# A change to a kernel

A Trainium2 kernel in raw Bass. Each change is traced through the code before it is run; then its result is given, and at the end why.

## The inputs

From the reference program:

~~~python
D_MODEL = 1024
BATCH = 1
SEQ = 2048
DEPTH = 2
DEC_BATCH = 8
DEC_SEQ = 4
PAST_LEN = 2048
PAGE_SIZE = 128
MIX_WIDTH = D_MODEL
RWKV_WIDTH = MIX_WIDTH // 2
RWKV_HEAD_DIM = 64
RWKV_HEADS = RWKV_WIDTH // RWKV_HEAD_DIM
DECAY_RANK = 64
ICLR_RANK = 64
DIFF_WIDTH = MIX_WIDTH - RWKV_WIDTH
DIFF_HEAD_DIM = 64
DIFF_K_DIM = 2 * DIFF_HEAD_DIM
DIFF_V_DIM = 2 * DIFF_HEAD_DIM
DIFF_HEADS = DIFF_WIDTH // DIFF_V_DIM
DIFF_QK = DIFF_HEADS * DIFF_K_DIM
SHIFT_COLS = 3 * RWKV_WIDTH + DECAY_RANK + ICLR_RANK
IN_COLS = SHIFT_COLS + RWKV_WIDTH + 2 * DIFF_QK + DIFF_WIDTH + DIFF_WIDTH
Q_BLOCK = 128
RMS_EPS = 1e-6
SUBLN_EPS = 1e-5
GN_EPS = 64e-5
kernel_name = "hymba_rwkv7_diffattn_step"
~~~

The reference program's inputs, by name, type and shape:

~~~text
x_prompt: float32 [1, 2048, 1024]
x_sample: float32 [8, 4, 1024]
cache_k: float32 [2, 160, 128, 4, 128]
cache_v: float32 [2, 160, 128, 4, 128]
page_table: int32 [8, 16]
state_rwkv: float32 [2, 8, 8, 64, 64]
state_shift: float32 [2, 8, 1664]
norm_w: float32 [2, 1024]
w_in: float32 [2, 1024, 4224]
shift_mu: float32 [2, 1664]
decay_w0: float32 [2, 512]
decay_lora_b: float32 [2, 64, 512]
iclr_a0: float32 [2, 512]
iclr_lora_b: float32 [2, 64, 512]
key_k: float32 [2, 512]
key_a: float32 [2, 512]
bonus_r_k: float32 [2, 8, 64]
lnx_w: float32 [2, 512]
lnx_b: float32 [2, 512]
lam_q1: float32 [2, 64]
lam_k1: float32 [2, 64]
lam_q2: float32 [2, 64]
lam_k2: float32 [2, 64]
subln_w: float32 [2, 128]
w_out: float32 [2, 1024, 1024]
final_norm_w: float32 [1024]
~~~

## The kernel

This version passes the check below. Parts that the changes do not touch are left out, as marked.

~~~python
import math
from contextlib import ExitStack
import concourse.bass as bass
from concourse import mybir
from concourse.alu_op_type import AluOpType as ALU
ACT = mybir.ActivationFunctionType
AX = mybir.AxisListType
F32 = mybir.dt.float32
F32R = mybir.dt.float32r
I32 = mybir.dt.int32
P = 128
ARENA = 49000
D = 1024
KT = D // P
SEQ = 2048
NS = 32
TOK = SEQ + NS
DEPTH = 2
COLS = 4224
CB = COLS // P
NT = SEQ // P
GRP = 512
# ... lines 23 to 26 left out
CH = 64
NC = GRP // CH
C_LINKS = 2 * 16 + 2 * 16 + 5
LEVELS = (2, 4, 8, 16, 32)
DECAY = math.exp(-0.5)
HEADS = 4
SUBLN_EPS = 1e-5
ORDER = [t for i in range(NT // 2) for t in (i, NT - 1 - i)]
BLOCKS = [i // 4 + 1 for i in ORDER]
FIRST = [sum(BLOCKS[:i]) for i in range(NT + 1)]
# ... lines 37 to 40 left out
class Mark:
    def __init__(self, sem, per, unit=1, credit=0):
        self.sem, self.per, self.unit, self.credit, self.j = sem, per, unit, credit, 0
    def inc(self, ins):
        ins.then_inc(self.sem, self.unit)
        self.j += 1
    def link(self, eng, n, ins):
        self.inc(ins)
        self.wait(eng, n, self.j)
    def wait(self, eng, n, j):
        assert 0 < j <= self.per
        eng.wait_ge(self.sem, (n * self.per + j + self.credit) * self.unit)
        if eng is Mark.pe and not isinstance(n, int):
            eng.sem_inc(Mark.tick, 1)
# ... lines 55 to 57 left out
    def wait_ge(self, eng, n, j):
        if isinstance(n, int) and n == 0:
            return
        eng.wait_ge(self.sem, ((n - 1) * self.per + j) * self.unit)
# ... lines 62 to 69 left out
    def end(self, eng, l, k, leader=False):
# ... lines 71 to 84 left out
def build(nc, ins, outs):
# ... lines 86 to 89 left out
    with ctx:
# ... lines 91 to 105 left out
        bank = [psum[:, i, :] for i in range(8)]
        ident = sb("ident", [P, P])
# ... lines 108 to 129 left out
        xt, ht = cv(2, D), cv(2, D)
        sqj, st = cv(D), cv(8)
# ... lines 132 to 136 left out
        a_xs = [sem("a_x0"), sem("a_x1")]
        a_ssq, a_var, a_rstd, a_h, a_tr, a_ev, a_nw = [sem("a_" + n) for n in ("ssq", "var", "rstd", "h", "tr", "ev", "nw")]
# ... lines 139 to 146 left out
        B_bd, K_bd, R_bd = cv(NC, P), cv(NC, P), cv(2, NC, P)
        SMB, SMK = cv(NC, 2, P), cv(NC, 2, P)
        A_tok, Bh_tok, Kh_tok = cv(NC, P), cv(NC, P), cv(NC, P)
        bd_zero = arena[:, bd0:cv.at]
        prm, dpr, lwp = cv(4, 16), cv(4, 8), cv(4, 2, P)
        raw, rawl, gate, lin = cv(3, GRP + 1), cv(GRP + 1), cv(GRP), cv(GRP)
        cop, xk, xr = cv(4, GRP), cv(GRP), cv(GRP)
        ld, ta, L = cv(GRP), cv(GRP), cv(GRP)
        E, Ei = cv(2, NC, CH + 1), cv(GRP)
        kkr, kks, rn, kkn, kf, bb, rkb = [cv(GRP) for _ in range(7)]
        bv, sg = cv(2, GRP), cv(2, GRP)
        RAV, BKh, kst = cv(NC, 3, CH), cv(NC, 2, CH), cv(2, GRP)
        X, XT, Yl = cv(NC, P), cv(NC, P), cv(NC, P)
        V_tok, MV, Uv, U, WT = cv(NC, CH), cv(NC, CH), cv(NC, CH), cv(NC, CH), cv(NC, P)
        Z = cv(4, 2, CH)
        yc, ysq, ysb, mix = cv(GRP), cv(GRP), cv(GRP), cv(GRP)
        fst = cv(4, NC)
        mS, mR, mX1, mL, ones_b = cv(P), cv(GRP), cv(P), cv(len(LEVELS), P), cv(P)
        r_sems = []
        def mark(name, per, unit=1, credit=0):
            m = Mark(psem("r_" + name), per, unit, credit)
            r_sems.append(m.sem)
            return m
        NL = len(LEVELS)
# ... lines 171 to 181 stand in the diff
        x0t, xx, xt_ok = mark("xt_first", 4), mark("x_added", 2 * NL), mark("xt_copied", 2 * NL)
        avE, bkE = mark("av_out", 1), mark("bk_out", 1)
        yP, yD, xP, tP = mark("y_made", 2 * NL), mark("y_masked", 2 * NL), mark("x_made", 2 * NL), mark("x_turned", 2 * NL)
        mvP, mvA, wtP, wtA, uvP, uvA = [mark(n, 1) for n in ("mv_made", "mv_out", "wt_made", "wt_out", "uv_made", "uv_out")]
        uP, uD, zP, zD, yAll = mark("u_made", NC), mark("u_summed", NC), mark("z_made", NC), mark("z_new", NC), mark("y_all", 1)
        F_SUM, F_NEG, F_YC, F_VAR, F_REC, F_YN, F_Y2, F_MIX = range(1, 9)
        fD, fA, fP = mark("post_vector", 8), mark("post_scalar", 4), mark("post_tensor", 1)
        FA_SQ, FA_RT, FA_C0, FA_C1 = range(1, 5)
        hs = lambda h: slice(64 * h, 64 * h + 64)
        c8 = lambda v: v.rearrange("p (c t) -> p c t", c=NC)
        c4b = lambda g: bank[g].rearrange("p (c t) -> p c t", c=4)
        gq = lambda g: slice(4 * g, 4 * g + 4)
# ... lines 194 to 200 left out
        def dyn(start, n):
            return slice(start, start + n) if isinstance(start, int) else bass.ds(start, n)
        def rwkv_sync(sp, l):
            for dst, src in ((mS, "mS"), (mR, "mR"), (mX1, "mX1"), (mL, "mL"), (ones_b, "ones_b")):
                sp.dma_start(dst, ins[src]).then_inc(r_cst, 16)
            sp.dma_start(prm[:, :, :], ins["prm"][bass.ds(l * 4, 4)].rearrange("c p k -> p c k")).then_inc(r_cst, 16)
            sp.dma_start(lwp[:, :, :, :], ins["lorap"][bass.ds(l, 1)].rearrange("l p c a k -> (l p) c a k")).then_inc(r_cst, 16)
            def pair(s_, p_):
                if p_ is None:
                    return
                n, cb, tg = p_
                if cb == 0:
                    free_lora.wait_before(sp, tg)
                    sp.dma_start(rawl[:, :], PT[bass.ds(l * COLS + 12 * P, P), dyn(tg * GRP, GRP + 1)]).then_inc(r_inl, 16)
                free_raw.wait_before(sp, n)
                for j in (1, 0, 2):
                    sp.dma_start(raw[:, j, :], PT[bass.ds(l * COLS + (j * RW + cb * P), P), dyn(tg * GRP, GRP + 1)]).then_inc(r_in, 16)
                pD.wait_ge(sp, n, sD_SG)
# ... lines 219 to 225 stand in the diff
                    act.wait_ge(r_inl, (tg + 1) * 16)
                    lA.inc(act.activation(cop[:, 3, :], rawl[:, 1:GRP + 1], ACT.Copy, scale=dpr[:, 0, 3:4]))
                act.wait_ge(r_in, (n + 1) * 48)
                for j in (1, 0, 2):
                    pA.inc(act.activation(cop[:, j, :], raw[:, j, 1:GRP + 1], ACT.Copy, scale=dpr[:, cb, j:j + 1]))
                if cb == 0:
                    lD.wait(act, tg, 1)
                    lA.inc(act.activation(lin[0:64, :], lin[0:64, :], ACT.Tanh))
                    lA.close()
# ... lines 235 to 248 stand in the diff
                if k == 0:
                    fD.wait(act, n, F_YC)
                    fA.inc(act.activation(ysq[:, :], yc[:, :], ACT.Square))
                elif k == 1:
                    fD.wait(act, n, F_VAR)
                    fA.inc(act.activation(fst[:, 2, :], fst[:, 1, :], ACT.Sqrt, bias=eps_gn[:, :], scale=1.0 / CH))
                elif k == 2:
                    fP.wait(act, n, 1)
                    for h in range(2):
                        fA.inc(act.activation(c8(ysb[hs(h), :]), psum[0:64, 6:8, :].rearrange("p b (c q) -> p (b c) q", c=4)[:, :, hs(h)], ACT.Copy))
                    fA.close()
                elif k == 3:
                    fD.wait(act, n, F_MIX)
                    act.dma_start(MT[cb * P:(cb + 1) * P, dyn(tg * GRP, GRP)], mix[:, :]).then_inc(r_out, 16)
            def pair(s_, p_):
                if p_:
                    prep(p_)
                    n = p_[0]
                    scK.wait(act, n, 1)
                    kcp.inc(act.activation(kst[:, 0, :], bank[2], ACT.Copy))
                    for g in range(2):
                        tP.wait(act, n, g + 1)
                        xt_ok.inc(act.activation(X[:, gq(g), :], c4b(g), ACT.Copy))
                    scK.wait(act, n, 2)
                    kcp.inc(act.activation(kst[:, 1, :], bank[3], ACT.Copy))
                    tAV.wait(act, n, 1)
                    tw4 = psum[:, 4:6, :].rearrange("p b (c q) -> p (b c) q", c=4)
                    act.activation(A_tok[0:64, :, 0:64], tw4[0:64, :, 0:64], ACT.Copy)
                    act.activation(A_tok[64:128, :, 64:128], tw4[0:64, :, 64:128], ACT.Copy)
                    act.activation(V_tok[0:64, :, :], tw4[64:128, :, 0:64], ACT.Copy)
                    avE.inc(act.activation(V_tok[64:128, :, :], tw4[64:128, :, 64:128], ACT.Copy))
# ... lines 280 to 282 left out
                if p_:
                    tBK.wait(act, n, 1)
                    tw6 = psum[:, 6:8, :].rearrange("p b (c q) -> p (b c) q", c=4)
                    act.activation(Bh_tok[0:64, :, 0:64], tw6[0:64, :, 0:64], ACT.Copy)
                    act.activation(Bh_tok[64:128, :, 64:128], tw6[0:64, :, 64:128], ACT.Copy)
                    act.activation(Kh_tok[0:64, :, 0:64], tw6[64:128, :, 0:64], ACT.Copy)
                    bkE.inc(act.activation(Kh_tok[64:128, :, 64:128], tw6[64:128, :, 64:128], ACT.Copy))
                    mvP.wait(act, n, 1)
                    mvA.inc(act.activation(MV[:, :, :], c8(bank[4]), ACT.Copy))
                    for v in range(NL - 1):
                        for g in range(2):
                            tP.wait(act, n, 2 * v + g + 3)
                            xt_ok.inc(act.activation(XT[:, gq(g), :], c4b(g), ACT.Copy))
# ... lines 296 to 298 left out
                    for g in range(2):
                        w_ = act.activation(WT[:, gq(g), :], c4b(g), ACT.Copy)
                    wtA.inc(w_)
                    uvP.wait(act, n, 1)
                    uvA.inc(act.activation(Uv[:, :, :], c8(bank[5]), ACT.Copy))
                    for m in (kcp, xt_ok, avE, bkE, mvA, wtA, uvA):
                        m.close()
                elif s_:
                    post(s_, 2)
                if s_:
                    post(s_, 3)
            units(act, pair)
            for c in range(4):
                act.dma_start(outs["sp"][bass.ds(l * RW + c * P, P), :], Z[:, c, 0, :]).then_inc(r_out, 16)
# ... lines 313 to 319 stand in the diff
                    return
                n, cb, tg = p_
                q = cb % 2
                smK.wait_ge(pool, n, 2)
                pD.wait(pool, n, sD_XK)
                pG.link(pool, n, pool.tensor_tensor(kkr[:, :], xk[:, :], prm[:, cb, 6:7].to_broadcast([P, GRP]), ALU.mult))
                pG.inc(pool.tensor_tensor(kks[:, :], kkr[:, :], kkr[:, :], ALU.mult))
                pA.wait(pool, n, sA_E)
                pG.link(pool, n, pool.tensor_tensor(RAV[:, :, 0, :], c8(xr[:, :]), E[:, q, :, 1:CH + 1], ALU.mult))
                for h in range(2):
                    r_ = pool.tensor_tensor(R_bd[hs(h), q, :, hs(h)], c8(xr[hs(h), :]), E[hs(h), q, :, 1:CH + 1], ALU.mult)
                pG.inc(r_)
                pA.wait(pool, n, sA_EI)
                pD.wait(pool, n, sD_KF2)
                for h in range(2):
                    pG.inc(pool.tensor_tensor(K_bd[hs(h), :, hs(h)], c8(kf[hs(h), :]), c8(Ei[hs(h), :]), ALU.mult))
                pG.wait(pool, n, sG_K1)
                pD.wait(pool, n, sD_B1)
                for h in range(2):
                    pe_ = E[hs(h), q, :, CH:CH + 1].to_broadcast([64, NC, CH])
                    pool.tensor_tensor(BKh[hs(h), :, 0, :], B_bd[hs(h), :, hs(h)], pe_, ALU.mult)
                    b_ = pool.tensor_tensor(BKh[hs(h), :, 1, :], K_bd[hs(h), :, hs(h)], pe_, ALU.mult)
                pG.link(pool, n, b_)
                pD.wait(pool, n, sD_BV)
                pG.link(pool, n, pool.tensor_tensor(bv[:, q, :], bv[:, q, :], prm[:, cb, 10:11].to_broadcast([P, GRP]), ALU.add))
                pG.close()
                for g in range(2):
                    kcp.wait(pool, n, g + 1)
                    for h in range(2):
                        k_ = pool.tensor_tensor(SMK[hs(h), gq(g), :, hs(h)], kst[hs(h), g, :].rearrange("p (c x t) -> p c x t", c=4, x=2),
                                                mS[hs(h), :].rearrange("p (x t) -> p x t", x=2).unsqueeze(1).to_broadcast([64, 4, 2, 64]), ALU.mult)
# ... lines 351 to 353 left out
        def rwkv_vector(dve, l):
            free_raw.grant(dve)
            free_lora.grant(dve)
            dve.sem_inc(r_out, 16)
            dve.wait_ge(r_cst, 16 * 7)
            dve.memset(Z[:, :, :, :], 0.0)
# ... lines 360 to 366 stand in the diff
                def mixed(out, j, mu, prev):
                    pA.wait(dve, n, j)
                    return dve.scalar_tensor_tensor(out, prev, prm[:, cb, mu:mu + 1], cop[:, mu, :], ALU.mult, ALU.add)
                if k == sD_XK:
                    if cb == 0:
                        lA.wait(dve, tg, 1)
                        lD.inc(dve.scalar_tensor_tensor(lin[:, :], rawl[:, 0:GRP], prm[:, 0, 3:4], cop[:, 3, :], ALU.mult, ALU.add))
                        lD.wait(dve, tg, 1)
                        dve.sem_inc(free_lora.sem, 1)
                        lD.close()
                    i_ = mixed(xk[:, :], sA_CK, 1, raw[:, 1, 0:GRP])
                elif k == sD_XR:
                    i_ = mixed(xr[:, :], sA_CR, 0, raw[:, 0, 0:GRP])
                elif k == sD_XV:
# ... lines 381 to 415 stand in the diff
                elif k == sD_BB:
                    i_ = dve.scalar_tensor_tensor(bb[:, :], ta[:, :], 1.0, kkn[:, :], ALU.add, ALU.mult)
                elif k in (sD_B0, sD_B1):
                    h = k - sD_B0
                    pD.wait(dve, n, sD_BB)
                    i_ = dve.scalar_tensor_tensor(B_bd[hs(h), :, hs(h)], c8(bb[hs(h), :]), 0.5, c8(Ei[hs(h), :]), ALU.mult, ALU.mult)
                elif k == sD_BV:
                    pP.wait(dve, n, sP_BO)
                    i_ = dve.tensor_tensor(c8(bv[:, q, :]), c8(bank[7]), RAV[:, :, 2, :], ALU.mult)
                pD.inc(i_)
            def chain(s_, c, half):
# ... lines 427 to 430 left out
                else:
                    zP.wait(dve, n, c + 1)
                    if c:
                        zD.wait(dve, n, c)
                    zD.inc(dve.scalar_tensor_tensor(Z[:, cb, (c + 1) % 2, :], Z[:, cb, c % 2, :], E[:, cb % 2, c, CH:CH + 1],
                                                    bank[1][:, c * CH:(c + 1) * CH], ALU.mult, ALU.add))
            def post(s_, k):
                n, cb, tg = s_
                bc = lambda v: v.unsqueeze(2).to_broadcast([P, NC, CH])
                if k == F_SUM:
                    yAll.wait(dve, n, 1)
                    i_ = dve.tensor_reduce(fst[:, 0, :], c8(bank[3]), AX.X, ALU.add)
                elif k == F_NEG:
                    fD.wait(dve, n, F_SUM)
                    i_ = dve.tensor_scalar(fst[:, 0, :], fst[:, 0, :], 1.0 / CH, None, ALU.mult)
                elif k == F_YC:
                    fD.wait(dve, n, F_NEG)
                    i_ = dve.tensor_tensor(c8(yc[:, :]), c8(bank[3]), bc(fst[:, 0, :]), ALU.subtract)
                elif k == F_VAR:
                    fA.wait(dve, n, FA_SQ)
                    i_ = dve.tensor_reduce(fst[:, 1, :], c8(ysq[:, :]), AX.X, ALU.add)
                elif k == F_REC:
                    fA.wait(dve, n, FA_RT)
                    i_ = dve.reciprocal(fst[:, 3, :], fst[:, 2, :])
                elif k == F_YN:
                    fD.wait(dve, n, F_REC)
                    i_ = dve.tensor_tensor(c8(yc[:, :]), c8(yc[:, :]), bc(fst[:, 3, :]), ALU.mult)
                elif k == F_Y2:
                    fA.wait(dve, n, FA_C1)
                    pG.wait(dve, n, sG_BV)
                    i_ = dve.scalar_tensor_tensor(ysb[:, :], ysb[:, :], prm[:, cb, 9:10], bv[:, cb % 2, :], ALU.mult, ALU.add)
                elif k == F_MIX:
                    fD.wait(dve, n, F_Y2)
                    dve.wait_ge(r_out, (n + 1) * 16)
                    i_ = dve.scalar_tensor_tensor(mix[:, :], sg[:, cb % 2, :], 0.5, ysb[:, :], ALU.mult, ALU.mult)
                fD.inc(i_)
            def pair(s_, p_):
                todo = list(range(1, sD_BV + 1)) if p_ else []
                for c in range(NC if s_ else 0):
                    for half in range(2):
                        chain(s_, c, half)
                        if todo:
                            prep(p_, todo.pop(0))
                for k in todo:
                    prep(p_, k)
# ... lines 476 to 478 left out
                if p_:
                    n = p_[0]
                    for g in range(2):
                        scB.wait(dve, n, g + 1)
                        for h in range(2):
                            i_ = dve.tensor_tensor(SMB[hs(h), gq(g), :, hs(h)], bank[g][hs(h)].rearrange("p (c x t) -> p c x t", c=4, x=2),
                                                   mS[hs(h), :].rearrange("p (x t) -> p x t", x=2).unsqueeze(1).to_broadcast([64, 4, 2, 64]), ALU.mult)
                        smB.inc(i_)
                    wide = lambda m: m.unsqueeze(1).to_broadcast([P, 4, P])
                    for g in range(2):
                        smB.wait(dve, n, g + 1)
                        x0t.link(dve, n, dve.tensor_tensor(XT[:, gq(g), :], SMB[:, gq(g), 1, :], wide(mX1[:, :]), ALU.mult))
                        x0t.inc(dve.tensor_tensor(XT[:, gq(g), :], XT[:, gq(g), :], wide(ident[:, :]), ALU.add))
                    for v in range(NL):
# ... lines 493 to 498 stand in the diff
                            xP.wait(dve, n, 2 * v + g + 1)
                            dst = X if v < NL - 1 else XT
                            if v < NL - 1:
                                xt_ok.wait(dve, n, 2 * v + g + 1) if v == 0 else xx.wait(dve, n, 2 * v - 1 + g)
                            else:
# ... lines 504 to 511 left out
                    for m in (pD, smB, x0t, yD, xx):
                        m.close()
                elif s_:
                    for k in range(F_VAR, F_MIX + 1):
                        post(s_, k)
                if s_:
                    for m in (uD, zD, fD):
                        m.close()
# ... lines 520 to 526 stand in the diff
                    if cb == 0:
                        lA.wait(pe, tg, 2)
                    i_ = pe.matmul(bank[4], lwp[:, cb, 0, :], lin[:, :], start=True, stop=True)
                elif k == sP_ZA:
# ... lines 531 to 537 stand in the diff
                pP.inc(i_)
            def chain(s_, c, half):
                n, cb, tg = s_
                col = slice(c * CH, (c + 1) * CH)
                zc = Z[:, cb, c % 2, :]
                if half == 0:
                    if c:
                        zD.wait(pe, n, c)
# ... lines 546 to 549 left out
                else:
# ... lines 551 to 553 left out
                    if c == NC - 1:
# ... lines 555 to 558 left out
                return mm
            def turn(g, out, src):
                for c in range(4 * g, 4 * g + 4):
                    mm = pe.transpose(out[:, (c - 4 * g) * P:(c - 4 * g + 1) * P], src(c), ident[:, :])
                return mm
            def pair(s_, p_):
# ... lines 565 to 577 stand in the diff
                    if p_:
                        bkE.wait(pe, p_[0], 1)
                    for c in range(NC):
                        mm = pe.transpose(bank[6 + c // 4][0:64, (c % 4) * P:(c % 4 + 1) * P], yc[:, c * CH:(c + 1) * CH], ident[:, :])
                    fP.inc(mm)
                if p_:
                    n = p_[0]
                    pD.wait(pe, n, sD_B1)
                    pG.wait(pe, n, sG_R)
                    for g in range(2):
                        scB.inc(group(g, bank[g], lambda c: B_bd[:, c, :], lambda c: RAV[:, c, 0:2, :]))
                    pG.wait(pe, n, sG_K1)
                    scK.inc(group(0, bank[2], lambda c: K_bd[:, c, :], lambda c: RAV[:, c, 0:2, :]))
                    pA.wait(pe, n, sA_TA)
                    for g in range(2):
                        mm = turn(g, bank[4 + g], lambda c: RAV[:, c, 1:3, :])
                    tAV.inc(mm)
                    for g in range(2):
# ... lines 596 to 600 left out
                    pG.wait(pe, n, sG_BH)
                    pD.wait(pe, n, sD_BV)
# ... lines 603 to 605 left out
                    for v in range(NL):
# ... lines 607 to 609 left out
                        if v == 0:
                            avE.wait(pe, n, 1)
                            smK.wait(pe, n, 2)
                            for c in range(NC):
# ... lines 614 to 633 left out
                    for c in range(NC):
# ... lines 635 to 638 left out
                    for m in (pP, scB, tAV, scK, tBK, yP, xP, mvP, wtP, uvP):
# ... lines 640 to 649 left out
        kT, qz, vT, vtok = cv(SEQ), cv(2, SEQ), cv(SEQ), cv(NT, P)
        cg, csg, cmix = cv(SEQ), cv(SEQ), cv(SEQ)
        S = cv(3, 2, SEQ)
        PT_ = cv(2, NT, P)
        O, osq = cv(NT, P), cv(P)
        mxp, nm, l12, cc_, ssq, fs = cv(2, 2, 8), cv(2, 2), cv(NT, 2), cv(2, 2), cv(NT), cv(NT)
# ... lines 656 to 663 left out
        NB = FIRST[NT]
# ... lines 665 to 669 left out
        mx_ok, ex_ok, cb_ok = cmark("max", NT), cmark("exp", NT), cmark("diff", NT)
        pt_ok, pa_ok = cmark("turned", NB), cmark("turned_out", NB)
        pv_ok, o_ok, on_ok = cmark("pv", NT), cmark("o_out", NT), cmark("o_scaled", 4)
        rt_ok, ot_ok, oe_ok = cmark("root", 1), cmark("o_turned", 4), cmark("head", 4, credit=4)
        gt_ok, sg_ok = cmark("gate_tanh", 1), cmark("gate", 1)
# ... lines 675 to 691 left out
        def attn_scalar(act, l):
            act.wait_ge(c_lam.sem, 1)
            act.activation(lamv[:, 2:4], lamv[:, 0:2], ACT.Exp).then_inc(c_lam.sem, 1)
            with act.Fori(0, HEADS) as h:
                for g in range(4):
                    vt_ok.wait(act, h, g + 1)
                    ve_ok.inc(act.activation(vtok[:, 4 * g:4 * g + 4, :], bank[6 + g % 2].rearrange("p (c t) -> p c t", c=4), ACT.Copy))
                def exp(s_, a):
# ... lines 700 to 703 left out
                    return act.activation(S[:, s_ % 3, a, 0:w], S[:, s_ % 3, a, 0:w], ACT.Exp, bias=nm[:, s_ % 2, a:a + 1], accum_out=l12[:, i, a:a + 1])
                for s_ in range(NT + 2):
                    exps = [0, 1] if 1 <= s_ <= NT else []
                    nb = BLOCKS[s_ - 2] if s_ >= 2 else 0
                    for j in range(max(nb, 2)):
# ... lines 709 to 712 left out
                        if j < nb:
# ... lines 714 to 716 left out
                            pa_ok.inc(act.activation(PT_[:, s_ % 2, 4 * j:4 * j + w, :], bank[4 + G % 2][:, 0:w * P].rearrange("p (c t) -> p c t", t=P), ACT.Copy))
                    if s_ >= 2:
                        i = ORDER[s_ - 2]
                        pv_ok.wait(act, h, s_ - 1)
                        act.activation(O[:, i, :], bank[6 + s_ % 2][:, 0:P], ACT.Copy)
                        o_ok.inc(act.activation(osq[:, :], bank[6 + s_ % 2][:, 0:P], ACT.Square, accum_out=ssq[:, i:i + 1]))
                    if s_ == 3:
                        act.wait_ge(c_g.sem, (h + 1) * 16)
                        gt_ok.inc(act.activation(csg[:, :], cg[:, :], ACT.Tanh, scale=0.5))
                cl.wait(act, h, C_LINKS - 1)
                rt_ok.inc(act.activation(fs[:, :], fs[:, :], ACT.Sqrt))
# ... lines 728 to 732 left out
        def attn_vector(dve, l):
# ... lines 734 to 743 left out
            lk(dve.tensor_tensor(lamv[:, 4:5], lamv[:, 3:4], lamv[:, 2:3], ALU.subtract), 2)
            lk(dve.tensor_tensor(lamv[:, 5:6], lamv[:, 4:5], sub[:, 1:2], ALU.subtract), 3)
            lk(dve.tensor_scalar(sub[:, 3:4], sub[:, 0:1], sub[:, 2:3], 0.5, ALU.mult, ALU.mult), 4)
            dve.sem_inc(tick, 1)
            with dve.Fori(0, HEADS) as h:
                def scores_out(s_, j):
# ... lines 750 to 752 left out
                    for a in range(2):
                        ps_ = bank[2 * (J % 2) + a]
                        if w:
                            x_ = dve.tensor_scalar(S[:, s_ % 3, a, j * GRP:j * GRP + w], ps_[:, 0:w], 0.125, NEG, ALU.mult, ALU.max, accum_out=mxp[:, s_ % 2, a, j:j + 1])
# ... lines 757 to 784 left out
                o_ok.wait(dve, h, NT)
# ... lines 786 to 879 left out
            def tile(i, t, u, n):
                sp.wait_ge(d_y, t + 1)
                sp.dma_start(mt[u][:, :, 0:n], MT[:, dslice(t, n)].rearrange("(k p) t -> p k t", p=P)).then_inc(d_mt[u], 16)
                sp.wait_ge(d_xs[u], (i + 1) * 16)
                sp.dma_start(xo[0:n, u, :], xcur[dslice(t, n), :]).then_inc(d_mt[u], 16)
            each_tile(sp, tile)
        def out_scalar(act, l):
            for s_ in d_xs + d_ys:
                act.sem_inc(s_, 16)
            def tile(i, t, u, n):
                act.wait_ge(d_res, t + 1)
                act.dma_start(xcur[dslice(t, n), :], xo[0:n, u, :]).then_inc(d_xs[u], 16)
                act.activation(osq2[0:n, :], xo[0:n, u, :], ACT.Square, accum_out=ost2[0:n, u:u + 1]).then_inc(d_ssq, 1)
                act.wait_ge(d_ssq, t + 1)
                act.activation(ost2[0:n, 2 + u:3 + u], ost2[0:n, u:u + 1], ACT.Sqrt, bias=eps_rms[0:n, :], scale=1.0 / D).then_inc(d_rt, 1)
                act.wait_ge(d_y, t + 3)
                act.dma_start(outs["y"][dslice(t, n), :], yo[0:n, u, :]).then_inc(d_ys[u], 16)
            each_tile(act, tile)
            for u in range(2):
                act.wait_ge(d_xs[u], 16 * (NT // 2 + 2 - u))
                act.wait_ge(d_ys[u], 16 * (NT // 2 + 2 - u))
        def out_vector(dve, l):
            dve.sem_inc(d_y, 2)
            dve.wait_ge(d_cst, 32)
            def tile(i, t, u, n):
                dve.wait_ge(d_mt[u], (i + 1) * 32)
                dve.wait_ge(d_mm, t + 1)
                for q in range(2):
                    r_ = dve.tensor_tensor(xo[0:n, u, q * GRP:(q + 1) * GRP], bank[2 * u + q][0:n, :], xo[0:n, u, q * GRP:(q + 1) * GRP], ALU.add)
                r_.then_inc(d_res, 1)
                dve.wait_ge(d_rt, t + 1)
                dve.reciprocal(ost2[0:n, 4 + u:5 + u], ost2[0:n, 2 + u:3 + u]).then_inc(d_rc, 1)
                dve.wait_ge(d_rc, t + 1)
                dve.wait_ge(d_ys[u], (i + 1) * 16)
                dve.scalar_tensor_tensor(yo[0:n, u, :], xo[0:n, u, :], ost2[0:n, 4 + u:5 + u], fw[0:n, :], ALU.mult, ALU.mult).then_inc(d_y, 1)
# ... lines 915 to 918 left out
            def tile(i, t, u, n):
                pe.wait_ge(d_mt[u], (i + 1) * 32)
                pe.wait_ge(d_y, t + 1)
                for q in range(2):
                    for k in range(KT):
                        mm = pe.matmul(bank[2 * u + q][0:n, :], mt[u][:, k, 0:n], wo[:, k, q * GRP:(q + 1) * GRP], start=(k == 0), stop=(k == KT - 1))
                mm.then_inc(d_mm, 1)
# ... lines 926 to 962 left out
        def rsmp_scalar(act, l):
# ... lines 964 to 966 left out
            act.activation(t_tw[0:64, :], t_dif[0:64, 12, :], ACT.Tanh).then_inc(t_a, 1)
            act.wait_ge(t_d, 5)
            act.activation(t_zw[:, :, :], t_zw[:, :, :], ACT.Tanh, scale=0.5).then_inc(t_a, 1)
            act.wait_ge(t_d, 6)
            act.activation(t_ta[:, :, :], t_ta[:, :, :], ACT.Tanh, scale=0.5).then_inc(t_a, 1)
            act.wait_ge(t_p, P_SS)
            act.activation(t_rn[:, :, :], bank[2][:, 0:P].rearrange("p (c t) -> p c t", c=4), ACT.Sqrt).then_inc(t_a, 1)
            act.wait_ge(t_d, 8)
            act.activation(t_E[:, :, :, 1:5].rearrange("p c b t -> p (c b) t"), t_L[:, :].rearrange("p (g t) -> p g t", t=4), ACT.Exp).then_inc(t_a, 1)
            act.activation(t_Ei[:, :, :], t_L[:, :].rearrange("p (c t) -> p c t", c=4), ACT.Exp, scale=-1.0).then_inc(t_a, 1)
            act.activation(t_sg[:, :, :], t_gate[:, :, :], ACT.Tanh, scale=0.5).then_inc(t_a, 1)
            act.wait_ge(t_p, P_AV)
            act.activation(t_AVt[0:64, :, :], bank[4][0:64].rearrange("p (c t) -> p c t", c=4), ACT.Copy).then_inc(t_a, 1)
            act.wait_ge(t_p, P_BK)
            act.activation(t_BKt[0:64, :, :], bank[7][0:64].rearrange("p (c t) -> p c t", c=4), ACT.Copy).then_inc(t_a, 1)
            act.wait_ge(t_p, P_MV)
            act.activation(t_MV[0:NS, :, :], bank[0][0:NS].rearrange("p (c t) -> p c t", c=8), ACT.Copy).then_inc(t_a, 1)
            act.wait_ge(t_p, P_WT)
            act.activation(t_WR[:, :, :, 0:4].rearrange("p c b t -> p (c b) t"), bank[1][:, 0:P].rearrange("p (g t) -> p g t", t=4), ACT.Copy).then_inc(t_a, 1)
            act.wait_ge(t_p, P_UT)
            act.activation(grp(t_UT[:, :, :]), bank[2][:, 0:256].rearrange("p (g t) -> p g t", t=8)[:, :, 0:4], ACT.Copy).then_inc(t_a, 1)
            act.wait_ge(t_p, P_U)
            act.activation(t_AVt[0:NS, :, :], bank[3][0:NS].rearrange("p (c t) -> p c t", c=4), ACT.Copy).then_inc(t_a, 1)
            act.wait_ge(t_p, P_YD)
            act.activation(grp(t_y[:, :, :]), bank[2][:, 0:256].rearrange("p (g t) -> p g t", t=8)[:, :, 4:8], ACT.Copy).then_inc(t_a, 1)
            act.wait_ge(t_d, T_YC)
            act.activation(t_ys[:, :, :], t_yc[:, :, :], ACT.Square).then_inc(t_a, 1)
            act.wait_ge(t_p, P_VAR)
            act.activation(t_rs[:, :, :], bank[1][:, 0:P].rearrange("p (c t) -> p c t", c=4), ACT.Sqrt, bias=eps_gn[:, :]).then_inc(t_a, 1)
# ... lines 996 to 1093 left out
        def rsmp_tensor(pe, l):
            hs = lambda h: slice(64 * h, 64 * h + 64)
# ... lines 1096 to 1223 left out
        def satt_scalar(act, l):
# ... lines 1225 to 1229 left out
            act.activation(vt_s[0:NS, :], bank[0][0:NS], ACT.Copy).then_inc(u_pa.sem, 1)
            act.wait_ge(u_q.sem, 2)
            act.sem_inc(tick, 1)
            with act.Fori(0, 8) as b:
# ... lines 1234 to 1247 left out
                act.activation(PTs[:, :, :], bank[0].rearrange("p (j r) -> p j r", j=NP), ACT.Copy)
                tc_ok.inc(act.activation(PTn[0:NS, :], bank[1][0:NS, 0:NS], ACT.Copy))
                pv2.wait(act, b, 1)
                ob_ok.inc(act.activation(Ob[0:NS, :], bank[2][0:NS], ACT.Copy))
                of_ok.wait(act, b, 1)
                os_ok.inc(act.activation(O_s[:, :, bass.ds(b * 4, 4)], diag(bank[0]), ACT.Copy))
# ... lines 1254 to 1256 left out
            act.activation(ors[:, :, :], bank[0][:, 0:P].rearrange("p (c t) -> p c t", c=4), ACT.Sqrt, bias=u_lamv[:, 6:7], scale=1.0 / P).then_inc(u_pa.sem, 1)
            act.activation(sg_s[:, :, :], g_s[:, :, :], ACT.Tanh, scale=0.5).then_inc(u_pa.sem, 1)
# ... lines 1259 to 1264 left out
        def satt_vector(dve, l):
# ... lines 1266 to 1277 left out
            for a in range(2):
                for h in range(4):
                    r = slice(64 * a, 64 * a + 64)
# ... lines 1281 to 1286 left out
            lk(dve.tensor_tensor(u_lamv[:, 4:5], u_lamv[:, 3:4], u_lamv[:, 2:3], ALU.subtract))
            lk(dve.tensor_tensor(u_lamv[:, 5:6], u_lamv[:, 4:5], u_sub[:, 1:2], ALU.subtract))
# ... lines 1289 to 1292 left out
            with dve.Fori(0, 8) as b:
# ... lines 1294 to 1300 left out
                n_ok.link(dve, b, p2)
                dve.tensor_reduce(u_st[0:NS, 0:1], Pn[0:NS, :], AX.X, ALU.max)
                sc2.wait(dve, b, 4)
                ul.link(dve, b, dve.tensor_reduce(u_st[0:NS, 1:2], psum[0:NS, 4:8, :], AX.XY, ALU.max))
                ul.link(dve, b, dve.tensor_tensor(u_st[0:NS, 1:2], u_st[0:NS, 0:1], u_st[0:NS, 1:2], ALU.max))
                m_ok.inc(dve.tensor_scalar(u_st[0:NS, 2:3], u_st[0:NS, 1:2], -0.125, None, ALU.mult))
                e2_ok.wait(dve, b, 1)
                ul.link(dve, b, dve.tensor_tensor(u_st[0:NS, 5:6], u_st[0:NS, 3:4], u_st[0:NS, 4:5], ALU.add))
                ul.link(dve, b, dve.reciprocal(u_st[0:NS, 5:6], u_st[0:NS, 5:6]))
# ... lines 1310 to 1317 left out
            lk(dve.reciprocal(ors[:, :, :], ors[:, :, :]))
# ... lines 1319 to 1322 left out
        def satt_tensor(pe, l):
            kt_ok.grant(pe)
            pe.wait_ge(u_in.sem, 16 * 11)
            for h in range(4):
                mm = pe.transpose(bank[0][0:NS, h * P:(h + 1) * P], vT_s[:, h, :], ident[:, :])
# ... lines 1328 to 1331 left out
            with pe.Fori(0, 8) as b:
# ... lines 1333 to 1342 left out
                for p in range(NP):
# ... lines 1344 to 1351 left out
                    for h in range(4):
                        mm = pe.transpose(bank[p % 2][:, h * P:(h + 1) * P], kpg[:, p % KS, h * P:(h + 1) * P], ident[:, :])
# ... lines 1354 to 1359 left out
                for j in range(NP):
                    pe.transpose(bank[0][:, j * NS:(j + 1) * NS], Pq[0:NS, j * PG:(j + 1) * PG], ident[0:NS, 0:NS])
                tt_ok.inc(pe.transpose(bank[1][0:NS, 0:NS], Pn[0:NS, :], ident[0:NS, 0:NS]))
# ... lines 1363 to 1377 left out
        ph = Phases(nc, arrive, go, tick, [a_xs + [a_ssq, a_var, a_rstd, a_h, a_tr, a_ev, a_hi, a_nw], p_w + [p_w1, p_ws, p_z, p_mm, p_evA, p_evD] + p_st, r_sems, c_sems, t_sems, u_sems, d_sems], 7)
        block = ctx.enter_context(nc.Block())
        def tcols(t, n):
            return slice(t * P, t * P + n) if isinstance(t, int) else bass.ds(t * P, n)
        @block.sync
        def _(sp):
            sp.dma_start(ident[:, :], ins["ident"]).then_inc(c_ld, 16)
            sp.dma_start(xcur, x_in).then_inc(c_ld, 16)
            sp.wait_ge(c_ld, 32)
            with sp.Fori(0, DEPTH) as l:
                sp.dma_start(nw[:, :], norm_w[bass.ds(l, 1)].rearrange("l p k -> (l p) k")).then_inc(a_nw, 16)
                with sp.Fori(0, NT // 2) as i:
                    for u in range(2):
                        sp.wait_ge(a_h, i * 2 + (u + 1))
                        sp.dma_start(xt[:, u, :], xcur[bass.ds((i * 2 + u) * P, P), :]).then_inc(a_xs[u], 16)
                sp.wait_ge(a_h, NT + 1)
                sp.dma_start(xt[0:NS, 0, :], xcur[SEQ:TOK, :]).then_inc(a_xs[0], 16)
# ... lines 1395 to 1410 left out
        @block.scalar
        def _(act):
            act.wait_ge(c_ld, 32)
            act.wait_ge(c_eps, 2)
            with act.Fori(0, DEPTH) as l:
# ... lines 1416 to 1423 stand in the diff
                    act.wait_ge(a_tr, (t + 1) * 2)
                    act.activation(ht[0:n, u, :], xt[0:n, u, :], ACT.Copy, scale=st[0:n, 4 + u:5 + u]).then_inc(a_h, 1)
                    for q in range(2):
                        act.wait_ge(a_tr, t * 2 + (q + 1 + 4))
                        act.activation(h_hi[:, 4 * q:4 * q + 4, tcols(t, n)], bank[2 * u + q].rearrange("p (k t) -> p k t", k=4)[:, :, 0:n], ACT.Copy).then_inc(a_hi, 1)
                with act.Fori(0, NT // 2) as i:
                    for u in range(2):
                        tile(i, i * 2 + u, u, P)
                tile(NT // 2, NT, 0, NS)
# ... lines 1433 to 1437 left out
                with act.Fori(0, CB // 3) as j:
                    for u in range(3):
                        b = j * 3 + u
                        act.wait_ge(p_st[u], (j + 1) * 16)
                        for g in (0, 2, 4):
                            n = TG
                            act.wait_ge(p_mm, b * 5 + (g + 1 + 15))
                            act.activation(ost[u][:, 1 + g * TG:1 + g * TG + n], bank[g][:, 0:n], ACT.Copy).then_inc(p_evA, 1)
# ... lines 1446 to 1462 left out
        def _(pool):
            pool.memset(eps_rms[:, :], RMS_EPS).then_inc(c_eps, 1)
            pool.memset(eps_gn[:, :], GN_EPS).then_inc(c_eps, 1)
            with pool.Fori(0, DEPTH) as l:
# ... lines 1467 to 1469 left out
                with pool.Fori(0, CB // 3) as j:
                    for u in range(3):
                        b = j * 3 + u
                        nwb = nw[:, :].unsqueeze(2).to_broadcast([P, KT, P])
# ... lines 1474 to 1478 left out
                        pool.tensor_tensor(w_lo[u][:, :, :], wb[u][:, :, :], w_hi[u][:, :, :].bitcast(F32), ALU.subtract).then_inc(p_ws, 1)
# ... lines 1480 to 1483 left out
                rsmp_gpsimd(pool, l)
                ph.end(pool, l, 4)
                ph.end(pool, l, 5)
                ph.end(pool, l, 6)
        @block.vector
# ... lines 1489 to 1495 stand in the diff
                        dve.wait_ge(a_hi, t * 2 + (q + 1))
                        dve.tensor_tensor(h_lo[:, 4 * q:4 * q + 4, tcols(t, n)], bank[2 * u + q].rearrange("p (k t) -> p k t", k=4)[:, :, 0:n],
# ... lines 1498 to 1505 stand in the diff
                    dve.memset(ost[u][:, 0:1], 0.0).then_inc(p_z, 1)
                with dve.Fori(0, CB // 3) as j:
                    for u in range(3):
                        b = j * 3 + u
                        dve.wait_ge(p_st[u], (j + 1) * 16)
# ... lines 1511 to 1525 left out
        def _(pe):
            pe.wait_ge(c_ld, 32)
            with pe.Fori(0, DEPTH) as l:
                pe.sem_inc(a_tr, 4)
                def tile(t, u, n):
                    pe.wait_ge(a_h, t + 3)
                    for q in range(2):
                        pe.wait_ge(a_ev, t * 2 + (q + 1))
                        for k in range(4):
                            mm = pe.transpose(bank[2 * u + q][:, k * P:k * P + n], ht[0:n, u, (4 * q + k) * P:(4 * q + k + 1) * P], ident[0:n, 0:n])
                        mm.then_inc(a_tr, 1)
                with pe.Fori(0, NT // 2) as i:
                    for u in range(2):
                        tile(i * 2 + u, u, P)
                tile(NT, 0, NS)
                ph.end(pe, l, 0)
                pe.sem_inc(p_mm, 15)
                with pe.Fori(0, CB // 3) as j:
                    for u in range(3):
                        b = j * 3 + u
                        pe.wait_ge(p_ws, b + 4)
                        for g in range(5):
# ... lines 1548 to 1551 left out
                            col = slice(g * TG, (g + 1) * TG)
# ... lines 1553 to 1569 left out
def kernel(**inputs):
# ... lines 1571 to 1584 left out
    arr["prm"] = pr.reshape(DEPTH * 4, P, 16)
    lo = np.concatenate([f["decay_lora_b"], f["iclr_lora_b"]], 1)
    arr["lora"] = lo.reshape(DEPTH, P, 4, P).transpose(0, 2, 1, 3).reshape(DEPTH * 4, P, P)
    s_, t_ = np.arange(CH)[:, None], np.arange(CH)[None, :]
# ... lines 1589 to 1600 left out
    arr["ones_b"] = c_(np.kron(np.eye(2), np.ones((64, 64))))
# ... lines 1602 to 1613 left out
    s_, t_ = np.arange(NS)[:, None], np.arange(NS)[None, :]
# ... lines 1615 to 1630 left out
    arr["ident"] = np.eye(P, dtype=np.float32)
    nc = bacc.Bacc("TRN2", target_bir_lowering=False, num_devices=1)
    arrays, ins, outs = {}, {}, {}
    for n, a in arr.items():
        a = np.ascontiguousarray(a)
        arrays["in_" + n] = a
        ins[n] = nc.dram_tensor("in_" + n, a.shape, mybir.dt.from_np(a.dtype), kind="ExternalInput").ap()
# ... lines 1638 to 1648 left out
    hs = pt[:, :1664, SEQ + 1:].reshape(DEPTH, 1664, 8, 4)[:, :, :, 3].transpose(0, 2, 1)
    state = lambda a, b: a.reshape(DEPTH, 8, 64, b, 64).transpose(0, 3, 1, 4, 2)
    return (g["y"][:SEQ].reshape(1, SEQ, D), g["y"][SEQ:].reshape(8, 4, D), kp, vp, state(g["sp"], 1), hp,
            ks, vs, state(g["ss"], 8), hs)
~~~

## The check

Each version is built for the chip and then run in the instruction-level simulator with its race detector on. The run must end, and the outputs must be finite and agree with the reference within bounds. A version can fail by a data race, a semaphore race, a deadlock, NaN or inf, wrong values, a read of memory that it has not written, or a refusal by the build. The simulator fills memory that was never written with NaN and refuses most reads of bytes that still belong to an earlier tile. The race detector takes semaphore waits and drains, with what follows from them, as order. Queue order serves between TensorE's matmuls and transposes, except in the row-tile case below; on another engine it does not order a compute instruction's write after an earlier compute instruction's read, whatever the distance. It also counts as data races, when nothing orders them, two engines on one PSUM bank and 32-partition quadrant, reads included; two matmuls from different row tiles of one tiling mode into one bank and quadrant; and two Pool instructions in which different Q7 cores both read or both write the same 16 partitions, the cores being counted from each operand's start partition. A wait on an engine's compute instruction covers its earlier compute instructions. Most reads of SBUF or PSUM bytes last written under another tensor's name are refused, padding included.

## Change 1, to the kernel above

~~~diff
--- before.py
+++ after.py
@@ -171,11 +171,11 @@
         r_cst, r_in, r_inl, r_g, r_out = [mark(n, 1, 16).sem for n in ("cst", "in", "in_lora", "in_gate", "out")]
         r_once = mark("once", 1).sem
         free_raw, free_lora = mark("raw_free", 1, credit=1), mark("lora_free", 1, credit=1)
-        sA_CK, sA_CR, sA_CV, sA_TG, sA_TW, sA_TA, sA_E, sA_EI, sA_NRM = range(1, 10)
-        sD_XK, sD_XR, sD_XV, sD_SG, sD_LD, sD_SCAN, sD_KF1, sD_KF2, sD_RKB, sD_MAX, sD_REC1, sD_REC2, sD_KKN, sD_A, sD_BB, sD_B0, sD_B1, sD_BV = range(1, 19)
+        sA_CK, sA_CR, sA_CV, sA_TG, sA_TW, sA_LD, sA_TA, sA_KF, sA_E, sA_EI, sA_NRM = range(1, 12)
+        sD_XK, sD_XR, sD_XV, sD_SCAN, sD_KF2, sD_RKB, sD_MAX, sD_REC, sD_KKN, sD_A, sD_BB, sD_B0, sD_B1, sD_BV, sD_SG = range(1, 16)
         sG_KKR, sG_SQ, sG_R, sG_RB, sG_K0, sG_K1, sG_BH, sG_BV = range(1, 9)
-        sP_ZW, sP_ZA, sP_SS, sP_BO = range(1, 5)
-        pA, pD, pG, pP = mark("prep_scalar", 9), mark("prep_vector", 18), mark("prep_gpsimd", 8), mark("prep_tensor", 4)
+        sP_ZW, sP_ZA, sP_SS, sP_NB, sP_BO = range(1, 6)
+        pA, pD, pG, pP = mark("prep_scalar", 11), mark("prep_vector", 15), mark("prep_gpsimd", 8), mark("prep_tensor", 5)
         lA, lD = mark("lora_scalar", 2), mark("lora_vector", 1)
         scB, tAV, scK, tBK = mark("scores_b", 2), mark("turned_av", 1), mark("scores_k", 2), mark("turned_bk", 1)
         smB, kcp, smK = mark("masked_b", 2), mark("copied_k", 2), mark("masked_k", 2)
@@ -219,7 +219,7 @@
                 sp.dma_start(gate[:, :], PT[bass.ds(l * COLS + (GATE_ROW + cb * P), P), dyn(tg * GRP + 1, GRP)]).then_inc(r_g, 16)
             units(sp, pair)
         def rwkv_scalar(act, l):
-            act.wait_ge(r_once, 4)
+            act.wait_ge(r_once, 5)
             def prep(p_):
                 n, cb, tg = p_
                 if cb == 0:
@@ -235,14 +235,16 @@
                 act.wait_ge(r_g, (n + 1) * 16)
                 pA.inc(act.activation(sg[:, cb % 2, :], gate[:, :], ACT.Tanh, scale=0.5))
                 pP.wait(act, n, sP_ZW)
-                pA.inc(act.activation(ld[:, :], bank[4], ACT.Tanh, bias=dpr[:, cb, 4:5], scale=0.5))
+                pA.link(act, n, act.activation(ld[:, :], bank[4], ACT.Tanh, bias=dpr[:, cb, 4:5], scale=0.5))
+                pA.inc(act.activation(ld[:, :], ld[:, :], ACT.Copy, bias=-0.5 * DECAY, scale=-0.5 * DECAY))
                 pP.wait(act, n, sP_ZA)
-                pA.inc(act.activation(ta[:, :], bank[5], ACT.Tanh, bias=dpr[:, cb, 5:6], scale=0.5))
+                pA.link(act, n, act.activation(ta[:, :], bank[5], ACT.Tanh, bias=dpr[:, cb, 5:6], scale=0.5))
+                pA.inc(act.activation(kf[:, :], ta[:, :], ACT.Identity, bias=dpr[:, cb, 7:8], scale=dpr[:, cb, 6:7]))
                 pD.wait(act, n, sD_SCAN)
                 pA.inc(act.activation(E[:, cb % 2, :, 1:CH + 1], c8(L[:, :]), ACT.Exp))
                 pA.inc(act.activation(Ei[:, :], L[:, :], ACT.Exp, scale=-1.0))
                 pP.wait(act, n, sP_SS)
-                pA.inc(act.activation(rn[:, :], bank[6], ACT.Sqrt))
+                pA.inc(act.activation(rn[:, 0:8], bank[6][:, 0:8], ACT.Sqrt))
                 pA.close()
             def post(s_, k):
                 n, cb, tg = s_
@@ -313,7 +315,7 @@
             act.wait_ge(r_out, 16 * 21)
         def rwkv_gpsimd(pool, l):
             pool.memset(bd_zero[:, :], 0.0).then_inc(r_once, 1)
-            pool.wait_ge(r_once, 4)
+            pool.wait_ge(r_once, 5)
             pool.memset(E[:, :, :, 0:1], 1.0)
             def pair(s_, p_):
                 if p_ is None:
@@ -360,7 +362,8 @@
             dve.tensor_scalar(dpr[:, :, 0:4], prm[:, :, 0:4], -1.0, 1.0, ALU.mult, ALU.add).then_inc(r_once, 1)
             dve.tensor_scalar(dpr[:, :, 4:6], prm[:, :, 4:6], 0.5, None, ALU.mult).then_inc(r_once, 1)
             dve.tensor_scalar(dpr[:, :, 6:7], prm[:, :, 7:8], 0.5, None, ALU.mult).then_inc(r_once, 1)
-            dve.wait_ge(r_once, 4)
+            dve.tensor_scalar(dpr[:, :, 7:8], prm[:, :, 7:8], -0.5, 1.0, ALU.mult, ALU.add).then_inc(r_once, 1)
+            dve.wait_ge(r_once, 5)
             def prep(p_, k):
                 n, cb, tg = p_
                 q = cb % 2
@@ -381,35 +384,29 @@
                     pA.wait(dve, n, sA_CV)
                     i_ = dve.scalar_tensor_tensor(RAV[:, :, 2, :], c8(raw[:, 2, 0:GRP]), prm[:, cb, 2:3], c8(cop[:, 2, :]), ALU.mult, ALU.add)
                 elif k == sD_SG:
+                    pD.wait(dve, n, sD_BV)
+                    pA.wait(dve, n, sA_TG)
+                    i_ = dve.scalar_tensor_tensor(sg[:, q, :], sg[:, q, :], 1.0, gate[:, :], ALU.add, ALU.mult)
+                elif k == sD_SCAN:
                     pD.wait(dve, n, sD_XV)
                     dve.sem_inc(free_raw.sem, 1)
-                    pA.wait(dve, n, sA_TG)
-                    i_ = dve.scalar_tensor_tensor(sg[:, q, :], sg[:, q, :], 1.0, gate[:, :], ALU.add, ALU.mult)
-                elif k == sD_LD:
-                    pA.wait(dve, n, sA_TW)
-                    i_ = dve.tensor_scalar(ld[:, :], ld[:, :], 1.0, -0.5 * DECAY, ALU.add, ALU.mult)
-                elif k == sD_SCAN:
-                    pD.wait(dve, n, sD_LD)
+                    pA.wait(dve, n, sA_LD)
                     i_ = dve.tensor_tensor_scan(L[:, :], mR[:, :], ld[:, :], 0.0, ALU.mult, ALU.add)
-                elif k == sD_KF1:
-                    pA.wait(dve, n, sA_TA)
-                    i_ = dve.tensor_scalar(kf[:, :], ta[:, :], 1.0, dpr[:, cb, 6:7], ALU.subtract, ALU.mult)
                 elif k == sD_KF2:
-                    pD.wait(dve, n, sD_KF1)
-                    i_ = dve.scalar_tensor_tensor(kf[:, :], kf[:, :], 1.0, xk[:, :], ALU.add, ALU.mult)
+                    pA.wait(dve, n, sA_KF)
+                    i_ = dve.tensor_tensor(kf[:, :], kf[:, :], xk[:, :], ALU.mult)
                 elif k == sD_RKB:
                     pD.wait(dve, n, sD_KF2)
                     i_ = dve.scalar_tensor_tensor(rkb[:, :], xr[:, :], prm[:, cb, 8:9], kf[:, :], ALU.mult, ALU.mult)
                 elif k == sD_MAX:
                     pA.wait(dve, n, sA_NRM)
-                    i_ = dve.tensor_scalar(rn[:, :], rn[:, :], 1e-12, None, ALU.max)
-                elif k in (sD_REC1, sD_REC2):
+                    i_ = dve.tensor_scalar(rn[:, 0:8], rn[:, 0:8], 1e-12, None, ALU.max)
+                elif k == sD_REC:
                     pD.wait(dve, n, sD_MAX)
-                    w = slice(0, 256) if k == sD_REC1 else slice(256, 512)
-                    i_ = dve.reciprocal(rn[:, w], rn[:, w])
+                    i_ = dve.reciprocal(rn[:, 0:8], rn[:, 0:8])
                 elif k == sD_KKN:
-                    pD.wait(dve, n, sD_REC2)
-                    i_ = dve.tensor_tensor(kkn[:, :], kkr[:, :], rn[:, :], ALU.mult)
+                    pP.wait(dve, n, sP_NB)
+                    i_ = dve.tensor_tensor(kkn[:, :], kkr[:, :], bank[6], ALU.mult)
                 elif k == sD_A:
                     pD.wait(dve, n, sD_KKN)
                     i_ = dve.scalar_tensor_tensor(RAV[:, :, 1, :], c8(kkn[:, :]), -1.0, E[:, q, :, 0:CH], ALU.mult, ALU.mult)
@@ -493,6 +490,8 @@
                         for g in range(2):
                             yP.wait(dve, n, 2 * v + g + 1)
                             yD.inc(dve.tensor_tensor(Yl[:, gq(g), :], c4b(g), wide(mL[:, v, :]), ALU.mult))
+                        if v == 0:
+                            prep(p_, sD_SG)
                         if s_ and v == 0:
                             post(s_, F_VAR)
                         for g in range(2):
@@ -520,7 +519,7 @@
             units(dve, pair)
         def rwkv_tensor(pe, l):
             pe.wait_ge(r_cst, 16 * 7)
-            pe.wait_ge(r_once, 4)
+            pe.wait_ge(r_once, 5)
             def prep(p_, k):
                 n, cb, tg = p_
                 if k == sP_ZW:
@@ -531,7 +530,12 @@
                     i_ = pe.matmul(bank[5], lwp[:, cb, 1, :], lin[:, :], start=True, stop=True)
                 elif k == sP_SS:
                     pG.wait(pe, n, sG_SQ)
-                    i_ = pe.matmul(bank[6], ones_b[:, :], kks[:, :], start=True, stop=True)
+                    for c in range(4):
+                        i_ = pe.matmul(bank[6][:, 2 * c:2 * c + 2], kks[:, c * P:(c + 1) * P], ones_b[:, 0:P:64], start=True, stop=True)
+                elif k == sP_NB:
+                    pD.wait(pe, n, sD_REC)
+                    for c in range(4):
+                        i_ = pe.matmul(bank[6][:, c * P:(c + 1) * P], rn[:, 2 * c:2 * c + 2].unsqueeze(2).to_broadcast([P, 2, 64]), ident[:, :], start=True, stop=True)
                 elif k == sP_BO:
                     pD.wait(pe, n, sD_RKB)
                     i_ = pe.matmul(bank[7], ones_b[:, :], rkb[:, :], start=True, stop=True)
@@ -565,13 +569,13 @@
                 if s_:
                     for c in range(NC):
                         chain(s_, c, 0)
-                        if p_ and c in (1, 2, 3):
-                            prep(p_, c)
+                        if p_ and c in (1, 2, 3, 5):
+                            prep(p_, min(c, 4))
                         if p_ and c == NC - 1:
                             prep(p_, sP_BO)
                         chain(s_, c, 1)
                 elif p_:
-                    for k in (sP_ZW, sP_ZA, sP_SS, sP_BO):
+                    for k in range(sP_ZW, sP_BO + 1):
                         prep(p_, k)
                 def out_turn():
                     fD.wait(pe, s_[0], F_YN)
@@ -1416,8 +1420,6 @@
                 act.wait_ge(c_ld, 32)
                 act.sem_inc(a_h, 2)
                 def tile(i, t, u, n):
-                    act.wait_ge(a_xs[u], (i + 1) * 16)
-                    act.activation(sqj[0:n, :], xt[0:n, u, :], ACT.Square, accum_out=st[0:n, u:u + 1]).then_inc(a_ssq, 1)
                     act.wait_ge(a_ssq, t + 1)
                     act.activation(st[0:n, 2 + u:3 + u], st[0:n, u:u + 1], ACT.Sqrt, bias=eps_rms[0:n, :], scale=1.0 / D).then_inc(a_var, 1)
                     act.wait_ge(a_rstd, t + 1)
@@ -1489,7 +1491,9 @@
         def _(dve):
             with dve.Fori(0, DEPTH) as l:
                 dve.sem_inc(a_ev, 4)
-                def tile(t, u, n):
+                def tile(i, t, u, n):
+                    dve.wait_ge(a_xs[u], (i + 1) * 16)
+                    dve.scalar_tensor_tensor(sqj[0:n, :], xt[0:n, u, :], 1.0, xt[0:n, u, :], ALU.mult, ALU.mult, accum_out=st[0:n, u:u + 1]).then_inc(a_ssq, 1)
                     dve.wait_ge(a_var, t + 1)
                     dve.reciprocal(st[0:n, 4 + u:5 + u], st[0:n, 2 + u:3 + u]).then_inc(a_rstd, 1)
                     for q in range(2):
@@ -1498,8 +1502,8 @@
                                           h_hi[:, 4 * q:4 * q + 4, tcols(t, n)].bitcast(F32), ALU.subtract).then_inc(a_ev, 1)
                 with dve.Fori(0, NT // 2) as i:
                     for u in range(2):
-                        tile(i * 2 + u, u, P)
-                tile(NT, 0, NS)
+                        tile(i, i * 2 + u, u, P)
+                tile(NT // 2, NT, 0, NS)
                 ph.end(dve, l, 0)
                 dve.sem_inc(p_evD, 2)
                 for u in range(3):
~~~

### Trace

1. Hunks in order.
   - Marks: `pA` goes 9→11, `pD` 18→15 with `sD_SG` last, `pP` 4→5 with new `sP_NB`.
   - Scalar prep: `r_once` target 5. `ld` is finished on scalar. `kf` is first written by scalar from `ta` and `dpr[...,7:8]`. `rn` and `bank[6]` are used at 8 columns.
   - Gpsimd: `r_once` target 5.
   - Vector setup: writes `dpr` column 7.
   - Vector prep: SG waits BV and TG. SCAN frees raw. KF2 is a plain multiply. MAX and REC take 8 columns. KKN reads `bank[6]` after `sP_NB`.
   - Vector pair: SG is issued at v == 0.
   - Tensor prep: SS is four 2-column matmuls, and NB is four matmuls with a broadcast stationary `rn`.
   - Tensor pair: prep at c = 1, 2, 3, 5, then BO at 7.
   - Phase 0: the squared sum moves from scalar to vector, touching `sqj`, `st`, `a_xs`, `a_ssq`.

2. Counts. Scalar increments per unit are three copies, TG, TW, LD, TA, KF, E, EI, NRM = 11, matching `mark("prep_scalar", 11)`. Vector has `range(1, sD_BV + 1)` = 14 plus SG = 15. Tensor has ZW, ZA, SS, NB, BO = 5; `min(c, 4)` maps 1, 2, 3, 5 to 1, 2, 3, 4. `r_once` gets one from Pool and four from vector, which is 5 at all four waits. The counts agree.

3. Phase 0. Does `sqj` race with its own previous write? For t = 0 vector waits `a_xs[0]` ≥ 16, writes `sqj` and `st[:,0:1]`, then waits `a_var` ≥ 1. Scalar posts that only after `a_ssq` ≥ 1, so the t = 0 write is complete before t = 1 writes `sqj`. At t = 2 the column `st[:,0:1]` was last read by the scalar Sqrt whose `a_var` was already waited for. SP reloads `xt[:,0]` after `a_h`, which scalar posts after `a_rstd`, itself after the vector read. The tail uses i = 8 and `a_xs[0]` ≥ 144, nine loads of 16. Ordered throughout.

4. Does the late SG leave `sg` or `gate` open? SG of unit n waits `pA` at TG, so it reads finished data. The next gate load has `pD.wait_ge(sp, n, sD_SG)`, value (n-1)*15+15, after the last gate reader. F_MIX of the same unit comes one pair later. By then vector has waited on its own `xx` increments from v ≥ 1, issued after SG, and a wait covers earlier instructions. `sg` is safe.

5. New scalar lines. `ld` is linked between TW and LD, and `ta` is linked before the Identity that reads it. `kf` is overwritten after ZA; its readers from the unit before (Pool K0/K1, vector RKB) were finished before tensor's score work that scalar already waited for in that pair. Identity takes pointer bias and scale, which ACTIVATE allows. `dpr` has 8 columns, so 7:8 is inside it. Algebra: ta·(p/2) + (1 − p/2) equals the old (ta − 1)·p/2 + 1; ld becomes −0.5·DECAY·(tanh + 1) as before.

6. New norm path. `kks[:, c*P:(c+1)*P]` as stationary and `ones_b[:, 0:P:64]` as moving give [128 tokens, 2 heads] in `bank[6]` columns 2c and 2c+1. Scalar reads only 0:8, all written. NB sends out[m, t] = rn[t, 2c + m//64], which is the per-head norm reciprocal back in channel layout. NB overwrites `bank[6]` after REC, which is after MAX, after the scalar read. The values fit.

7. First unit, `s_` absent. Tensor runs ZW, ZA, SS, NB, BO in a row, and vector runs preps 1..14 in a row. NB needs REC (8), REC needs MAX, MAX needs NRM, NRM needs SS. KKN (9) needs NB. BO needs RKB (6). No cycle there.

8. Middle units, both `s_` and `p_`. Vector runs `chain(s_, c, half)` and then one `todo.pop(0)`, giving:
   - after (0,0) XK, (0,1) XR
   - (1,0) XV, (1,1) SCAN
   - (2,0) KF2, (2,1) RKB
   - (3,0) MAX, (3,1) REC
   - (4,0) KKN, (4,1) A, and so on.

   Tensor runs chain(1,0), ZW, chain(1,1), chain(2,0), ZA, chain(2,1), chain(3,0), SS, chain(3,1), chain(4,0), chain(4,1), chain(5,0), NB, chain(5,1).

9. Early meetings. SCAN, after vector (1,1), needs ZW, which tensor issues before its own (1,1). KF2 after (2,0) needs ZA after tensor (2,0). MAX after (3,0) needs SS after tensor (3,0). These all advance.

10. Does KKN meet NB? KKN executes `pP.wait(dve, n, sP_NB)` after vector chain(4,0) and before vector chain(4,1). NB sits behind tensor chain(5,0), which begins with `if c: zD.wait(pe, n, c)`, here c = 5. `zD` is incremented once per chunk, in the vector half-1 branch: `zD.inc(dve.scalar_tensor_tensor(Z[:, cb, (c + 1) % 2, :], ...`. At KKN the vector engine has issued half 1 for chunks 0, 1, 2, 3 only, so `zD` stands at n_s*8 + 4, while tensor wants n_s*8 + 5. The fifth increment is in vector chain(4,1), queued after KKN.

11. Could anything else supply it? `zD = mark("z_new", NC)` has credit 0, and Mark.wait uses n*per + j. `pP`'s fourth increment comes only from NB. The tensor stream is printed as `chain(s_, c, 0)`, then prep for c in (1, 2, 3, 5), so NB cannot move ahead of the wait. The left-out lines 427 to 430 and 546 to 549 belong to half 0 and cannot provide the later half-1 instruction. Each engine's waits are taken in program order. Vector waits for tensor's NB; tensor waits for vector's chunk-4 state. The cycle closes.

12. Did the passing version have it? There KKN waited only for its own REC2, and the only late tensor dependency was BO for BV, eighteenth in the list and so after all sixteen chains. The cycle is new, from placing NB at c = 5.

13. Weighing. Phase 0, the set-up and the first unit appear ordered and legal. The first pair holding both a chained unit and a prepared unit stops on every schedule, with vector at KKN and tensor at chunk 5. No race found comes before it; the broadcast stationary operand is the only residual legality doubt. The forecast is a hang.

Verdict before the run: it deadlocks (chance of passing: 4 in 100).

### Result

The version was refused by the build.

~~~text
AssertionError: matmul: the stationary operand (lhsT) lowers to [[49000, 128], [1, 2], [0, 64]], which must be a [K, M] pattern with exactly one free dimension (got 3 dims including the partition dim); slice or rearrange lhsT so its free dims merge (the compiler back end: "RHS AP can only have one free dimension")
  line 651, in rwkv_tensor: units(pe, pair)
  line 195, in units: pair(None, (0, 0, 0))
  line 579, in pair: prep(p_, k)
  line 538, in prep: i_ = pe.matmul(bank[6][:, c * P:(c + 1) * P], rn[:, 2 * c:2 * c + 2].unsqueeze(2).to_broadcast([P, 2, 64]), ident[:, :], start=True, stop=True)
~~~

## Trying a fix

In the first unit (`pair(None, (0, 0, 0))`), `sP_NB` passes `rn[:, 2 * c:2 * c + 2].unsqueeze(2).to_broadcast([P, 2, 64])` as stationary operand. It lowers to 128 partitions plus [1, 2] and [0, 64]; steps 1 and 0 cannot merge, and only one free dimension is allowed. The change's NB line set this off. A repair can fill both 64-channel halves from one-dimensional operands: one broadcast column per head, written to its own output partitions `hs(h)`. That keeps the 8-column reciprocal. The refusal hides the cycle of steps 10 to 12: KKN precedes vector `chain(4,1)`, while NB follows tensor `chain(5,0)`, which needs that chain's fifth `zD`. Issuing NB at c = 4 needs only REC, queued before vector `chain(4,0)`.

~~~diff
--- before.py
+++ after.py
@@ -536,5 +536,6 @@
                     pD.wait(pe, n, sD_REC)
                     for c in range(4):
-                        i_ = pe.matmul(bank[6][:, c * P:(c + 1) * P], rn[:, 2 * c:2 * c + 2].unsqueeze(2).to_broadcast([P, 2, 64]), ident[:, :], start=True, stop=True)
+                        for h in range(2):
+                            i_ = pe.matmul(bank[6][hs(h), c * P:(c + 1) * P], rn[:, 2 * c + h:2 * c + h + 1].to_broadcast([P, 64]), ident[:, :], start=True, stop=True)
                 elif k == sP_BO:
                     pD.wait(pe, n, sD_RKB)
@@ -570,5 +571,5 @@
                     for c in range(NC):
                         chain(s_, c, 0)
-                        if p_ and c in (1, 2, 3, 5):
+                        if p_ and c in (1, 2, 3, 4):
                             prep(p_, min(c, 4))
                         if p_ and c == NC - 1:
~~~

Each stationary operand now has only [0, 64] as free dimension. The two heads write separate quadrants of `bank[6]`, with the same 128 rows, so neither start flag touches the other half. NB still increments `pP` once, on its last matmul. At c = 4 tensor needs four `zD`, already given, and REC; BO still meets BV at seven. Remaining risks are an output starting at partition 64, a zero-step stationary operand, and a fault in the untested rest of the change. Chance of passing: 77 in 100.

The patched version failed with a data race.

~~~text
PsumBankConflict: PSUM bank conflict (core 0): DVE READ(psum) and the earlier PE WRITE(psum) both use PSUM bank 1, partitions 0-31, and nothing orders them: the earlier instruction is PE instruction #4358 and engine DVE is only synchronized with PE instructions through #4349. Two engines may not access one 2048-byte PSUM bank within the same 32-partition quadrant at the same time, reads included and whether or not their bytes overlap (here partitions 0-127 on PE and 0-127 on DVE): the bank is one single-ported RAM per partition and the hardware does not arbitrate. On trn2 the NEFF runs to completion and NRT reports TRAINIUM_NC_ERROR_TYPE_PSUM_COLLISION (NRT_EXEC_COMPLETED_WITH_ERR, code 1004), a colliding read can return corrupted data and a colliding Activation or DVE write is mostly dropped; measured for every pairing of a PE write, an Activation read or write and a DVE read or write in one block, clean across quadrants and across banks. Order the two with a semaphore wait, or put them on different banks. (neuron-cc's scheduler fences such pairs, in a pass concourse does not run; T
~~~

### A second try, on top of the first

The run got past the build refusal and shows no hang; another fault now shows. PE #4358 writes bank 1, while DVE's read is ordered only after #4349. The likely pair is tensor's `scB` group 1, writing `bank[g]`, and vector's chunk-7 `zD` line, reading `bank[1]` after `zP`. Before the change, `sD_B1` was seventeenth in the list, so vector issued it after all sixteen chain halves and `pD.wait(pe, n, sD_B1)` covered every chain read. The change makes it thirteenth: it follows (6, 0), ahead of (6, 1) and (7, 1). Tensor's last printed `zD` wait, for c = 7, covers chunk 6 only. Tensor therefore needs the eighth `zD` of `s_` before `scB`; this also covers vector's earlier half-0 reads without moving the preps.

~~~diff
--- before.py
+++ after.py
@@ -588,4 +588,6 @@
                 if p_:
                     n = p_[0]
+                    if s_:
+                        zD.wait(pe, s_[0], NC)
                     pD.wait(pe, n, sD_B1)
                     pG.wait(pe, n, sG_R)
~~~

The eighth `zD` completes after vector's last read of `bank[1]`, so both `scB` groups follow it. No cycle arises: that chain needs `zP`, issued by tensor already, and BV before it needs BO, issued at c = 7. Increments stay unchanged, and NC equals the mark's `per`; the wait adds a `tick` increment like its neighbours. The remaining risk is another order that late B1 or BV supplied in left-out lines, or a numeric difference. Chance of passing: 80 in 100.

The patched version passed the check.

The passing run confirms the single-column operands and the added `zD` wait. The move to c = 4 was never run apart from the single-column operands, so the predicted hang stays unproven. It was not run on a chip. The patch cures both reported faults. NB now takes eight matmuls, two per `c`, in place of four, and both `scB` groups start only after vector's last chain read. The race message names no source line: that #4358 belongs to `scB` is inferred from the printed code, and the pass with the added wait bears it out. What vector's half-0 chain lines read stands in left-out lines, so that the wait is needed for them too cannot be checked here. The second try's "covers chunk 6 only" is inexact: seven increments cover chunks 0 to 6. No other printed place needs mending.

## Why change 1 failed

The deciding rule comes from the build's message: a stationary operand must lower, once the free dims that can merge have merged, to exactly one free dimension. Before the change there was no `sP_NB` step; `sP_SS` used the plain stationary `ones_b[:, :]`.

The first try's run showed a second fault, under the check's bank rule: two engines may not use one PSUM bank and 32-partition quadrant unless something orders them. Before the change, the place of `sD_B1` behind all chain halves protected the `scB` writes.

On a chip. The build refuses this version, so no program exists and nothing reaches a chip.

The trace in hindsight. Step 6 went wrong. It checked what NB computes and closed with "The values fit" without writing out the stationary pattern. Step 7 looked at the first unit, which already contains that matmul, only for a cycle, and rightly found none. The false statement is in step 13, which called the first unit "ordered and legal", left the operand as a "residual legality doubt" and forecast a hang in a later pair that the build never reached.

The hang of steps 10 and 11 holds on the printed code, but no run had NB at c = 5 with a legal operand. The patched version has NB at c = 4, where the four increments of `zD` already given are enough, so it lacks that cycle.

The trace also missed the race that the first try's run reported. Step 1 records the shorter `pD` list, but no step asks which waits relied on the old place of `sD_B1` after every chain half. That race lies behind the hang, so it could show only once both earlier faults were out of the way.

To carry over. When a change gives a matmul a broadcast or reshaped stationary operand, write out its lowered step and count pairs and check that the free dimensions merge into one, before tracing values or semaphores. When a change shortens a list of interleaved steps, ask of each wait on a step that moved earlier what else it used to cover.
